# A change to a kernel

A Trainium2 kernel in raw Bass. Each change is traced through the code before it is run; then its result is given, and at the end why.

## The inputs

From the reference program:

~~~python
D_MODEL = 1024
BATCH = 1
SEQ = 128
DEPTH = 2
DEC_BATCH = 1
DEC_SEQ = 512
PAST_LEN = 128
GRID_W = 64
N_HEADS = 16
N_KV_HEADS = 4
HEAD_DIM = 64
GROUP = N_HEADS // N_KV_HEADS
Q_W = N_HEADS * HEAD_DIM
KV_W = N_KV_HEADS * HEAD_DIM
CONV_W = D_MODEL // 2
CONV_K = 3
IN_W = Q_W + 2 * KV_W + 3 * CONV_W + 2 * D_MODEL
N_EXPERTS = 16
EC_FACTOR = 2
D_EXPERT = 1024
Q_BLOCK = 128
AXIS_DIM = HEAD_DIM // 2
ROPE_THETA = 10000.0
EPS = 1e-6
kernel_name = "hybrid_conv_gqa_ec_diffusion_step"
_drawn_inputs = setup_inputs
def setup_inputs(seed: int = 0) -> dict:
    key = jax.random.key(seed)
    ks = jax.random.split(key, 24)
    f32 = jnp.float32
    nrm = lambda k, s, sc: (jax.random.normal(k, s, f32) * sc)
    return {
        'x_prompt': nrm(ks[0], (BATCH, SEQ, D_MODEL), 1.0),
        'x_sample': nrm(ks[1], (DEC_BATCH, DEC_SEQ, D_MODEL), 1.0),
        'cache_k': nrm(ks[2], (DEC_BATCH, DEPTH, PAST_LEN, N_KV_HEADS, HEAD_DIM), 1.0),
        'cache_v': nrm(ks[3], (DEC_BATCH, DEPTH, PAST_LEN, N_KV_HEADS, HEAD_DIM), 1.0),
        'c': nrm(ks[4], (DEC_BATCH, D_MODEL), 1.0),
        'c_ctx': nrm(ks[5], (D_MODEL,), 1.0),
        'w_mod': nrm(ks[6], (DEPTH, D_MODEL, 6 * D_MODEL), 0.5 * D_MODEL ** -0.5),
        'b_mod': nrm(ks[7], (DEPTH, 6 * D_MODEL), 0.02),
        'norm1': 1.0 + nrm(ks[8], (DEPTH, D_MODEL), 0.02),
        'norm2': 1.0 + nrm(ks[9], (DEPTH, D_MODEL), 0.02),
        'w_in': nrm(ks[10], (DEPTH, D_MODEL, IN_W), D_MODEL ** -0.5),
        'q_norm': 1.0 + nrm(ks[11], (DEPTH, HEAD_DIM), 0.02),
        'k_norm': 1.0 + nrm(ks[12], (DEPTH, HEAD_DIM), 0.02),
        'conv_w': nrm(ks[13], (DEPTH, CONV_K, CONV_W), CONV_K ** -0.5),
        'w_conv_out': nrm(ks[14], (DEPTH, CONV_W, D_MODEL), CONV_W ** -0.5),
        'w_attn_out': nrm(ks[15], (DEPTH, Q_W, D_MODEL), Q_W ** -0.5),
        'w_o': nrm(ks[16], (DEPTH, D_MODEL, D_MODEL), D_MODEL ** -0.5),
        'w_router': nrm(ks[17], (DEPTH, D_MODEL, N_EXPERTS), D_MODEL ** -0.5),
        'w_gate': nrm(ks[18], (DEPTH, N_EXPERTS, D_MODEL, D_EXPERT), D_MODEL ** -0.5),
        'w_up': nrm(ks[19], (DEPTH, N_EXPERTS, D_MODEL, D_EXPERT), D_MODEL ** -0.5),
        'w_down': nrm(ks[20], (DEPTH, N_EXPERTS, D_EXPERT, D_MODEL), D_EXPERT ** -0.5),
        'final_norm': 1.0 + nrm(ks[21], (D_MODEL,), 0.02),
    }
def setup_inputs(seed=0):
    import zlib
    import numpy as np
    out = dict(_drawn_inputs(seed))
    spreads = {}
    factors = {'cache_k': 8.0,
     'cache_v': 7.39,
     'norm1': 2.803,
     'norm2': 6.439,
     'q_norm': 8.0,
     'k_norm': 3.068,
     'final_norm': 2.751}
    for name, (base, spread) in spreads.items():
        noise = np.random.default_rng([zlib.crc32(name.encode()), seed]).standard_normal(out[name].shape)
        drawn = base * np.exp(spread * noise) if base else spread * noise
        out[name] = __import__('jax').numpy.asarray(drawn.astype(out[name].dtype))
    for name, factor in factors.items():
        out[name] = (out[name] * factor).astype(out[name].dtype)
    return out
~~~

## The kernel

This version passes the check below. Parts that the changes do not touch are left out, as marked.

~~~python
from contextlib import ExitStack, contextmanager
import numpy as np
import concourse.bass as bass
from concourse import mybir
F32 = mybir.dt.float32
F32R = mybir.dt.float32r
ALU = mybir.AluOpType
ACT = mybir.ActivationFunctionType
AX = mybir.AxisListType
ds = bass.ds
P = 128
D = 1024
KT = D // P
DEPTH = 2
LAT, CTX = 512, 128
T = LAT + CTX
NT = T // P
LT = LAT // P
H, KV, HD = 16, 4, 64
GRID_W = 64
QW, KVW, CW = H * HD, KV * HD, D // 2
E = 16
DE = 1024
CAP_L = 2 * LAT // E
CAP_C = 2 * CTX // E
SL = CAP_L + CAP_C
PAST = 128
EPS = 1e-6
KEYS = PAST + LAT + CTX
AXD = HD // 2
HALF = AXD // 2
UW = 256
U5 = NT * UW
OQ, OK_, OV = 0, QW, QW + KVW
OGB = QW + 2 * KVW
OGC, OXI = OGB + CW, OGB + 2 * CW
OGA = OGB + 3 * CW
OGT = OGA + D
U_Q, U_K, U_V, U_CONV, U_GATE, U_GT, U_AO, U_WO = 0, 4, 5, 6, 12, 20, 24, 28
UNITS = 32
RING = 6
HI = 4
KH = KT // 2
MOD_BLOCKS = DEPTH * 12
MOD_GROUPS = 2
MP = 2 * MOD_BLOCKS // MOD_GROUPS
EP = 12
PP = 2 * EP
EU = EP * E
POOL_LO = (3, 8, 13, 18)
DVE_LO = [m for m in range(PP) if m not in POOL_LO]
SIDES = 22
PIECES = [(w, b, kh) for b in range(2) for w in range(2) for kh in range(2)] + [(2, b, kh) for kh in range(2) for b in range(2)]
ITEMS = NT * H
class Signal:
    def __init__(self, sem, per_layer, before=0):
        self.sem, self.per_layer, self.before = sem, per_layer, before
    def at(self, layer, n):
        return layer * self.per_layer + (self.before + n)
class Chain:
    def __init__(self, eng, per_layer):
        self.eng, self.per_layer, self.n, self.base = eng, per_layer, 0, 0
    def next(self):
        self.n += 1
        return self.base + self.n
    @contextmanager
    def loop(self, count, body):
        first, base = self.n, self.base
        with self.eng.Fori(0, count) as i:
            self.base = base + i * body
            yield i
        assert self.n - first == body, f"loop body: {self.n - first} steps"
        self.n, self.base = first + count * body, base
    @contextmanager
    def layers(self):
        first = self.n
        with self.eng.Fori(0, DEPTH) as layer:
            self.base = layer * self.per_layer
            yield layer
        assert self.n - first == self.per_layer, f"layer: {self.n - first} steps"
        self.n, self.base = first + DEPTH * self.per_layer, 0
def build(nc, x_prompt, x_sample, cache_k, cache_v, c, c_ctx, w_mod, b_mod, norm1, norm2, w_in, q_norm,
# ... lines 83 to 85 left out
    with ctx:
        KB = 1024
        B0 = 16640
        def at(name, shape, dt, off):
            return nc.alloc_sbuf_tensor_at(name, shape, dt, offset=B0 + off)
# ... lines 91 to 94 left out
        def small(name, shape, dt=F32):
            t = at(name, shape, dt, bump[0])
            n = 4
            for s in shape[1:]:
                n *= s
            bump[0] += (n + 31) // 32 * 32
            assert bump[0] <= 44 * KB, bump
            return t
        ident = small("ident", [P, P])
        slot_ids = small("slot_ids", [P, SL])
        cosT = small("cosT", [P, LT, HD])
# ... lines 106 to 163 left out
        G = at("G", [P, KT, T], F32, 112 * KB)
# ... lines 165 to 184 left out
        affhi = at("affhi", [P, NT, E], F32R, 27 * KB + 640)
        afflo = at("afflo", [P, NT, E], F32R, 155 * KB + 256)
# ... lines 187 to 193 left out
        S = at("S", [P, NT, 2, SL], F32R, 152 * KB)
        Sg_lat = at("Sg_lat", [P, LT, 2, CAP_L], F32R, 165 * KB)
        Sg_ctx = at("Sg_ctx", [P, 2, CAP_C], F32R, 27 * KB + 512)
        ST = at("ST", [SL, 2, T], F32R, 156 * KB)
# ... lines 198 to 200 left out
        ps = nc.alloc_psum_tensor("ps", [P, 8 * 512], F32)
        def bank(b, n=1):
            return ps[:, 512 * b:512 * (b + n)]
# ... lines 204 to 214 left out
        side = [bank(6), bank(7)]
        def sem(name):
            return ctx.enter_context(nc.semaphore(name))
# ... lines 218 to 231 left out
        def sig(name, per_layer, before=0):
            return Signal(sem(name), per_layer, before)
# ... lines 234 to 242 left out
        ring_done = sig("ring_done", EU, 2 * MOD_BLOCKS + HI)
# ... lines 244 to 296 left out
        side_ready = sig("side_ready", SIDES * E // 2)
        side_taken = [sig(f"side_taken{s}", SIDES // 2 * E // 2, 1) for s in range(2)]
# ... lines 299 to 303 left out
        ym_ready = sig("ym_ready", 2 * E, 2)
        yhi_ready = sig("yhi_ready", 2 * E)
        ylo_ready = sig("ylo_ready", 2 * E)
        def f32(ap):
            return ap.bitcast(F32)
        block = ctx.enter_context(nc.Block())
        @block.sync
        def _(sp):
# ... lines 312 to 322 left out
            def mod_piece(n):
                layer, j, kh = n // 24, n % 24 // 2, n % 2
                src = w_mod[layer].rearrange("(k p) n -> p k n", p=P)
                sp.dma_start(ring[n % RING][:, :, :], src[:, KH * kh:KH * (kh + 1), 512 * j:512 * (j + 1)])\
                  .then_inc(ring_loaded[n % RING].sem, 16)
# ... lines 328 to 342 left out
                def unit(u, b, src):
                    sp.wait_ge(wlo_ready.sem, wlo_ready.at(layer, u - 1))
                    nk = src.shape[1]
                    sp.dma_start(raw[b][:, 0:nk, :], src).then_inc(raw_loaded[b].sem, 16)
# ... lines 347 to 398 left out
            for t in range(NT):
                sp.wait_ge(xn_ready.sem, xn_ready.at(DEPTH, t + 1))
                sp.dma_start(ys[:, t, :] if t < LT else y_prompt[0], x[:, t, :]).then_inc(out_stored, 16)
            sp.wait_ge(out_stored, 16 * NT)
        @block.gpsimd
        def _(pool):
            ch = Chain(pool, 5)
            def rsqrt(ap, n, done):
                pool.tensor_scalar(ap, ap, 1.0 / n, EPS, ALU.mult, ALU.add).then_inc(pool_chain, 1)
                pool.wait_ge(pool_chain, ch.next())
                pool.tensor_tensor(ap, ap, minus_half[:, 0:1].broadcast_to(list(ap.shape)), ALU.pow).then_inc(done, 1)
# ... lines 410 to 437 left out
        def _(act):
# ... lines 439 to 445 left out
            act.wait_ge(act_chain, 1)
            act.activation(sc4[:, :, 0:2], sc[:, :, :], ACT.Copy).then_inc(silu_c_ready, 1)
            with act.Fori(0, MOD_GROUPS) as i:
                for n in range(MP):
                    act.wait_ge(ring_loaded[n % RING].sem, i * (16 * MP // RING) + 16 * (n // RING + 1))
                    act.wait_ge(ring_done.sem, i * MP + (n + 1))
                    act.activation(ring_hi[n % HI][:, :, :], ring[n % RING][:, :, :], ACT.Copy).then_inc(ring_split_hi.sem, 1)
                    last = MP // 2 - 1
                    for j in (range(last - 2, last + 1) if n == MP - 1 else ((n - 5) // 2,) if n % 2 and n >= 5 else ()):
                        act.wait_ge(ring_done.sem, i * MP + (HI + 2 * j + 2))
                        act.wait_ge(mod_cols_done, i * (MP // 2) + (j + 1))
                        act.activation(mod_rows[j % 2][:, :], ps[0:4, 512 * (j % 2):512 * (j % 2 + 1)], ACT.Copy)                           .then_inc(mod_rows_ready, 1)
            def squares(layer, t, row):
                if t >= 2:
                    act.wait_ge(sq_ready.sem, sq_ready.at(layer, NT * row + t - 1))
                act.activation(tp[t % 2], x[:, t, :], ACT.Square, accum_out=ss[:, row, t:t + 1]).then_inc(sq_ready.sem, 1)
            with act.Fori(0, DEPTH) as layer:
                def split(h, b, nk=KT, raw=raw):
                    if raw is raw_ao:
                        act.wait_ge(raw_ao_loaded[b].sem, raw_ao_loaded[b].at(layer, 16))
                    else:
                        own = 0 if isinstance(h, int) and h > U_AO // 2 else 1
                        act.wait_ge(raw_loaded[b].sem, raw_loaded[b].at(layer, (h + own) * 16))
                    act.wait_ge(unit_done.sem, unit_done.at(layer, 2 * h + (b - 1)))
                    act.activation(whi[b][:, 0:nk, :], raw[b][:, 0:nk, :], ACT.Copy).then_inc(whi_ready.sem, 1)
                def take(h, b, out, func=ACT.Copy, acc=accc):
                    act.wait_ge(unit_done.sem, unit_done.at(layer, 2 * h + (b + 1)))
                    act.activation(out, acc[b], func).then_inc(acc_taken[b].sem, 1)
# ... lines 474 to 476 left out
                act.wait_ge(rows_ready.sem, rows_ready.at(layer, 1))
                act.activation(gbc[:, :, :].rearrange("p s d -> p (s d)"), bank(4, 4), ACT.Copy).then_inc(rows_taken.sem, 1)
                act.wait_ge(rows_ready.sem, rows_ready.at(layer, 2))
                act.activation(g2mix[0:64, :], ps[0:64, 2048:3072], ACT.Copy)
                act.activation(g2mix[64:SL, :], ps[64:SL, 3072:4096], ACT.Copy).then_inc(rows_taken.sem, 1)
                for t in range(NT):
                    act.wait_ge(h32_ready.sem, h32_ready.at(layer, t + 1))
                    act.activation(hThi[:, :, t * P:(t + 1) * P], hb1[t % 2][:, :, :], ACT.Copy).then_inc(hi_ready.sem, 1)
                split(0, 0)
                with act.Fori(0, 2) as i:
# ... lines 487 to 494 left out
                for hf in range(2):
# ... lines 496 to 503 left out
                    act.wait_ge(acc_taken[u % 2].sem, acc_taken[u % 2].at(layer, (u + 2) // 2 + 1))
                    act.activation(zhi[:, 2 * hf:2 * hf + 2, :], gcs[:, :, :], ACT.Copy).then_inc(zhi_ready.sem, 1)
                    if hf == 0:
                        split((u + 4) // 2, (u + 4) % 2)
# ... lines 508 to 524 left out
                for kt in range(7):
                    if kt < 6:
                        src = ck[:, :] if kt == 0 else k[:, kt - 1, :]
                        act.wait_ge(ktp_ready.sem, ktp_ready.at(layer, kt - 1))
                        act.activation(ksp[kt % 2][:, 0].bitcast(F32R), src.rearrange("p (v d) -> p v d", v=KV).unsqueeze(2).to_broadcast(
                            [P, KV, 2, HD]), ACT.Copy).then_inc(khi_ready.sem, 1)
                    if kt:
                        act.wait_ge(ktp_ready.sem, ktp_ready.at(layer, kt))
                        act.activation(kst[:, :, :, (kt - 1) * P:kt * P], tp[(kt - 1) % 2].rearrange("p (s v n) -> p s v n", s=2, v=KV),
                                       ACT.Copy).then_inc(kst_ready.sem, 1)
                def query_halves(t):
                    act.wait_ge(qt_ready.sem, qt_ready.at(layer, t * 4))
                    act.activation(qsp[:, :, 0, :].bitcast(F32R), q[:, ds(t, 1), :].rearrange("p o (h d) -> p (o h) d", h=H),
                                   ACT.Copy).then_inc(qhi_ready.sem, 1)
                query_halves(0)
                act.wait_ge(qt_ready.sem, qt_ready.at(layer, 1))
                act.wait_ge(s_ready.sem, s_ready.at(layer, -4))
                act.activation(qs[0][:, :, :].rearrange("p h n -> p (h n)"), qtp, ACT.Copy).then_inc(qs_ready.sem, 1)
                def attend(t, nk, more=True):
                    base = t * H
                    def queries(g):
                        act.wait_ge(qt_ready.sem, qt_ready.at(layer, t * 4 + (g + 1)))
                        act.wait_ge(s_ready.sem, s_ready.at(layer, base + (4 * g - 4)))
                        act.activation(qs[g % 2][:, :, :].rearrange("p h n -> p (h n)"), qtp, ACT.Copy).then_inc(qs_ready.sem, 1)
                    act.wait_ge(o_ready.sem, o_ready.at(layer, t * 2))
                    for j in range(H):
                        if j % 4 == 1 and j // 4 < 3:
                            queries(j // 4 + 1)
                        act.wait_ge(nmax_ready.sem, nmax_ready.at(layer, base + (j + 1)))
                        act.wait_ge(pt_ready.sem, pt_ready.at(layer, base + (j - 1)))
                        act.activation(prob[j % 2][:, 0:nk * P], scores[j % 2][:, 0:nk * P], ACT.Exp,
                                       bias=nmax[:, j % 2:j % 2 + 1], accum_out=rsum[:, j:j + 1]).then_inc(p_ready.sem, 1)
                        if j == 12 and more:
                            query_halves(t + 1)
                    if more:
                        queries(4)
                    act.wait_ge(otp_ready.sem, otp_ready.at(layer, t + 1))
                    act.activation(oThi[:, :, ds(t * P, P)], bank(2, 2).rearrange("p (k n) -> p k n", k=KT), ACT.Copy).then_inc(ohi_ready.sem, 1)
                with act.Fori(0, LT) as t:
                    attend(t, 5)
                attend(LT, 1, more=False)
                act.wait_ge(oT_ready.sem, oT_ready.at(layer, NT))
                split(U_AO // 2, 0, KT, raw_ao)
                for j in range(4):
                    split((U_AO + j + 1) // 2, (j + 1) % 2, KT, raw_ao if j == 0 else raw)
                    act.wait_ge(mrg_ready.sem, mrg_ready.at(layer, j + 1))
                    act.activation(mhi[:, 2 * j:2 * j + 2, :].rearrange("p a n -> p (a n)"), tw[:, :], ACT.Copy).then_inc(mhi_ready.sem, 1)
                for u in range(U_WO + 1, UNITS):
                    split(u // 2, u % 2)
                act.wait_ge(x_ready.sem, x_ready.at(layer, 1))
                for t in range(NT):
                    squares(layer, t, 1)
                for t in range(NT):
                    act.wait_ge(xn_ready.sem, xn_ready.at(layer, NT + t + 1))
                    act.activation(xnhi[:, t, :], xnb2[t % 2][:, :], ACT.Copy).then_inc(hi_ready.sem, 1)
                act.wait_ge(lgsub_ready.sem, lgsub_ready.at(layer, 1))
                copy2 = act.activation(lg[:, :, :], lg[:, :, :], ACT.Exp)
                copy2.then_inc(lgexp_ready.sem, 1)
                act.wait_ge(aff_ready.sem, aff_ready.at(layer, 1))
                act.activation(affhi[:, :, :], aff[:, :, :], ACT.Copy).then_inc(affhi_ready.sem, 1)
                with act.Fori(0, E // 2) as p:
                    for m in range(PP + 4):
                        for e, r in ((0, m), (1, m - EP)):
                            if r in (9, 12):
                                b = int(r == 12)
                                act.wait_ge(hidT_ready.sem, hidT_ready.at(layer, p * 4 + (2 * e + b + 1)))
                                act.activation(hidhi[:, 4 * b:4 * b + 4, :].rearrange("p a n -> p (a n)"), hidT_ps[b],
                                               ACT.Copy).then_inc(hidhi_ready.sem, 1)
                        if m == 10:
                            for e in range(2):
                                for b in range(2):
                                    n = 7 + 2 * e + b
                                    act.wait_ge(side_ready.sem, side_ready.at(layer, p * SIDES + (n + 1)))
                                    out = ST[:, e, 0:LAT] if b == 0 else ST[:, e, LAT:T]
                                    act.activation(out, side[n % 2][0:SL, 0:LAT if b == 0 else CTX], ACT.Copy)\
                                       .then_inc(side_taken[n % 2].sem, 1)
                        if m < PP:
                            act.wait_ge(ring_loaded[m % RING].sem, ring_loaded[m % RING].at(layer, p * 64 + 16 * (m // RING + 1)))
                            act.wait_ge(ring_done.sem, ring_done.at(layer, p * PP + (m + 1 - HI)))
                            act.activation(ring_hi[m % HI][:, :, :], ring[m % RING][:, :, :], ACT.Copy).then_inc(ring_split_hi.sem, 1)
                        if m == 3:
                            for n in range(4):
                                out = (xg_lat[:, :], xg_ctx[:, :])[n // 2][:, 512 * (n % 2):512 * (n % 2 + 1)]
                                act.wait_ge(side_ready.sem, side_ready.at(layer, p * SIDES + (n + 1)))
                                act.activation(out, side[n % 2][0:(P, 2 * CAP_C)[n // 2], :], ACT.Copy).then_inc(side_taken[n % 2].sem, 1)
                            act.wait_ge(side_ready.sem, side_ready.at(layer, p * SIDES + 6))
                            src = side[1].rearrange("p (k e c) -> p k e c", k=4, e=2)
                            for dd in range(4, KT):
                                ins = act.activation(xsel[:, dd, :, 0:CAP_L], src[:, dd % 4], ACT.Identity,
                                                     bias=modl[:, 24 + dd, 0:1], scale=A2[:, dd, 0:1])
                            ins.then_inc(side_taken[1].sem, 1)
                            act.wait_ge(side_taken[1].sem, side_taken[1].at(layer, p * (SIDES // 2) + 3))
                            for b in range(2):
                                act.wait_ge(xsel_ready.sem, xsel_ready.at(layer, p + 1))
                                act.activation(xhi[:, 4 * b:4 * b + 4], xsel[:, 4 * b:4 * b + 4], ACT.Copy).then_inc(xhi_ready.sem, 1)
                        for e, r in ((0, m), (1, m - EP)):
                            if r in (5, 9):
                                b = int(r == 9)
                                act.wait_ge(ring_done.sem, ring_done.at(layer, p * PP + (EP * e + 4 * b + 2)))
                                act.activation(hid[b][:, :], gate_ps[b], ACT.Silu).then_inc(silu_ready.sem, 1)
                            if r in (14, 15):
                                b = r - 14
                                act.wait_ge(ym_ready.sem, ym_ready.at(layer, p * 4 + (2 * e + b + 1)))
                                cols = slice(512 * b, 512 * (b + 1))
                                act.activation(yhi[:, e, cols], ym[:, e, cols], ACT.Copy).then_inc(yhi_ready.sem, 1)
            act.wait_ge(x_ready.sem, x_ready.at(DEPTH, 0))
            for t in range(NT):
                squares(DEPTH, t, 0)
        @block.tensor
        def _(pe):
# ... lines 635 to 638 left out
            pe.wait_ge(params_loaded, 160)
            pe.transpose(ps[:, 0:P], rowsA[:, :], ident[:, :])
            pe.transpose(ps[:, P:P + 40], rowsB[:, :], ident[0:40, 0:40]).then_inc(setup_tp, 1)
            pe.wait_ge(silu_c_ready, 2)
            with pe.Fori(0, MOD_GROUPS) as i:
                def mod_columns(j):
                    pe.wait_ge(mod_rows_ready, i * (MP // 2) + (j + 3))
                    for a in range(4):
                        ins = pe.matmul(ps[:, ds(i * (4 * MP) + (1024 + 2 * (4 * j + a)), 2)], mod_rows[j % 2][:, a * P:(a + 1) * P],
                                        sum_halves[:, :], start=True, stop=True)
                    ins.then_inc(mod_cols_done, 1)
                for j in range(MP // 2):
                    pe.wait_ge(mod_rows_ready, i * (MP // 2) + (j + 1))
                    for kh in range(2):
                        n = 2 * j + kh
                        pe.wait_ge(ring_split_lo.sem, i * MP + (n + 1))
                        for kk in range(KH):
                            for w in (ring_hi[n % HI], ring_lo[n % RING]):
                                ins = pe.matmul(ps[0:4, 512 * (j % 2):512 * (j % 2 + 1)], sc4[:, KH * kh + kk, :], w[:, kk, :],
                                                start=(n % 2 == 0 and kk == 0 and w is ring_hi[n % HI]),
                                                stop=(kh == 1 and kk == KH - 1 and w is ring_lo[n % RING]))
                        ins.then_inc(ring_done.sem, 1)
                    if j:
                        mod_columns(j - 1)
                mod_columns(MP // 2 - 1)
            with pe.Fori(0, DEPTH) as layer:
# ... lines 665 to 674 left out
                def transpose_tile(n, t, src):
                    pe.wait_ge(xn_ready.sem, xn_ready.at(layer, n * NT + t + 1))
                    if t >= 2:
                        pe.wait_ge(h32_ready.sem, h32_ready.at(layer, n * NT + t - 1))
                    for j in range(KT):
                        ins = pe.transpose(tp[t % 2][:, j * P:(j + 1) * P], src[:, j * P:(j + 1) * P], ident[:, :])
                    ins.then_inc(tp_ready.sem, 1)
                for t in range(NT):
                    transpose_tile(0, t, xnb1[t % 2])
                def columns(h, b, ahi, alo, nk=KT, k0=0):
                    pe.wait_ge(wlo_ready.sem, wlo_ready.at(layer, 2 * h + (b + 1)))
                    pe.wait_ge(acc_taken[b].sem, acc_taken[b].at(layer, h))
                    for a, pieces in ((0, ((0, 384), (384, T))), (1, ((0, 256), (256, T)))):
                        for kk in range(nk):
                            for n, (w, xx) in enumerate(((whi, ahi), (whi, alo), (wlo, ahi))):
                                for lo, hi in pieces:
                                    ins = pe.matmul(accc[b][:, a * T + lo:a * T + hi], w[b][:, kk, a * P:(a + 1) * P],
                                                    xx[:, k0 + kk, lo:hi], start=(kk == 0 and n == 0),
                                                    stop=(kk == nk - 1 and n == 2))
                    ins.then_inc(unit_done.sem, 1)
                def rows(h, b, ahi, alo):
                    pe.wait_ge(wlo_ready.sem, wlo_ready.at(layer, 2 * h + (b + 1)))
                    pe.wait_ge(acc_taken[b].sem, acc_taken[b].at(layer, h))
                    for t in range(NT):
                        for kk in range(KT):
                            for n, (w, xx) in enumerate(((whi, ahi), (wlo, ahi), (whi, alo))):
                                ins = pe.matmul(acc[b][:, t * UW:(t + 1) * UW], xx[:, kk, t * P:(t + 1) * P], w[b][:, kk, :],
                                                start=(kk == 0 and n == 0), stop=(kk == KT - 1 and n == 2))
                    ins.then_inc(unit_done.sem, 1)
# ... lines 704 to 729 left out
                def queries(t, g):
                    if g == 0:
                        pe.wait_ge(qsplit.sem, qsplit.at(layer, t + 1))
                    pe.wait_ge(qs_ready.sem, qs_ready.at(layer, t * 4 + g))
                    for h in range(4):
                        ins = pe.transpose(qtp[:, h * P:(h + 1) * P], qsp[:, 4 * g + h].rearrange("p a d -> p (a d)"), ident[:, :])
                    ins.then_inc(qt_ready.sem, 1)
# ... lines 737 to 812 left out
                for t in range(NT):
                    ins = pe.transpose(bank(7)[:, t * E:(t + 1) * E], work[:, t * P:(t + 1) * P], ident[0:E, 0:E])
                ins.then_inc(slotsT_ready.sem, 1)
                pe.wait_ge(lo_ready.sem, lo_ready.at(layer, 2 * NT))
                pe.sem_inc(waits_passed, 1)
                with pe.Fori(0, E // 2) as p:
                    def side_use(n):
                        pe.wait_ge(side_taken[n % 2].sem, side_taken[n % 2].at(layer, p * (SIDES // 2) + n // 2))
                        return side[n % 2]
                    pe.wait_ge(S_ready.sem, S_ready.at(layer, p + 1))
                    for n in range(4):
                        out = side_use(n)[0:(P, 2 * CAP_C)[n // 2], :]
                        cols = slice(512 * (n % 2), 512 * (n % 2 + 1))
                        tiles = (range(LT), (LT,))[n // 2]
                        for t in tiles:
                            for part in (xnhi, xnlo):
                                chosen = Sg_lat[:, t] if n < 2 else Sg_ctx[:, :, :]
                                ins = pe.matmul(out, chosen.rearrange("p e c -> p (e c)"), part[:, t, cols], start=(t == tiles[0] and part is xnhi),
                                                stop=(t == tiles[-1] and part is xnlo))
                        ins.then_inc(side_ready.sem, 1)
                    for b in range(2):
                        out = side_use(4 + b)
                        for j in range(4):
                            ins = pe.transpose(out[:, j * P:(j + 1) * P], xg_lat[:, (4 * b + j) * P:(4 * b + j + 1) * P], ident[:, :])
                        ins.then_inc(side_ready.sem, 1)
                    out = side_use(6)
                    pe.sem_inc(waits_passed, 1)
                    for j in range(KT):
                        ins = pe.transpose(out[:, j * 2 * CAP_C:(j + 1) * 2 * CAP_C], xg_ctx[:, j * P:(j + 1) * P],
                                           ident[0:2 * CAP_C, 0:2 * CAP_C])
                    ins.then_inc(side_ready.sem, 1)
                    for m in range(PP):
                        e, r = m // EP, m % EP
# ... lines 846 to 848 left out
                        if m in POOL_LO:
                            pe.wait_ge(pool_split_lo.sem, pool_split_lo.at(layer, p * len(POOL_LO) + (POOL_LO.index(m) + 1)))
                        else:
                            pe.wait_ge(ring_split_lo.sem, ring_split_lo.at(layer, p * len(DVE_LO) + (DVE_LO.index(m) + 1)))
                        if kh == 0:
                            free = (hidlo_ready, hid_ready, ym_ready)[w]
                            pe.wait_ge(free.sem, free.at(layer, p * 4 + (2 * e + b - 1)))
                        if w == 2 and b == 0:
                            pe.wait_ge(hidlo_ready.sem, hidlo_ready.at(layer, p * 4 + (2 * e + kh + 1)))
                        out = (gate_ps, up_ps, down_ps)[w][b]
                        for kk in range(KH):
                            k8 = KH * kh + kk
                            ahi, alo = (xhi[:, k8, e, :], xlo[:, k8, e, :]) if w < 2 else (hidhi[:, k8, :], hidlo[:, k8, :])
                            for n, (a, ww) in enumerate(((ahi, ring_hi[m % HI]), (ahi, ring_lo[m % RING]), (alo, ring_hi[m % HI]))):
                                ins = pe.matmul(out, a, ww[:, kk, :], start=(k8 == 0 and n == 0), stop=(k8 == KT - 1 and n == 2))
                        ins.then_inc(ring_done.sem, 1)
                        if r in (5, 8):
                            b = int(r == 8)
                            pe.wait_ge(hid_ready.sem, hid_ready.at(layer, p * 4 + (2 * e + b + 1)))
                            for j in range(4):
                                ins = pe.transpose(hidT_ps[b][:, j * SL:(j + 1) * SL], hid[b][:, j * P:(j + 1) * P],
                                                   ident[0:SL, 0:SL])
                            ins.then_inc(hidT_ready.sem, 1)
                        if m == 6:
                            for e in range(2):
                                for b in range(2):
                                    out = side_use(7 + 2 * e + b)
                                    for n, t in enumerate(range(LT) if b == 0 else (LT,)):
                                        ins = pe.transpose(out[0:SL, n * P:(n + 1) * P], f32(S[:, t, e, :]), ident[:, :])
                                    ins.then_inc(side_ready.sem, 1)
                            out = side_use(11)
                            for e in range(2):
                                for t in range(NT):
                                    for part in (affhi, afflo):
                                        ins = pe.matmul(out[0:SL, 2 * e:2 * e + 2], S[:, t, e, :], part[:, t, ds(p * 2, 2)],
                                                        start=(t == 0 and part is affhi), stop=(t == NT - 1 and part is afflo))
                            ins.then_inc(side_ready.sem, 1)
                    pe.wait_ge(side_taken[0].sem, side_taken[0].at(layer, p * (SIDES // 2) + 6))
                    for b in range(2):
                        pe.wait_ge(ylo_ready.sem, ylo_ready.at(layer, p * 4 + (3 + b)))
                        for t in range(NT):
                            out = side_use(12 + NT * b + t)
                            for n, (e, part) in enumerate(((0, yhi), (0, ylo), (1, yhi), (1, ylo))):
                                ins = pe.matmul(out[:, :], ST[:, e, t * P:(t + 1) * P], part[:, e, 512 * b:512 * (b + 1)],
                                                start=(n == 0), stop=(n == 3))
                            ins.then_inc(side_ready.sem, 1)
        @block.vector
        def _(dve):
            ch = Chain(dve, DVE_STEPS)
            for signal, n in ((wlo_ready, 2), (acc_taken[0], 1), (acc_taken[1], 1), (pts_ready, 1), (o_ready, 1),
                              (oT_ready, 1), (hid_ready, 2), (hidlo_ready, 2), (ym_ready, 2), (side_taken[0], 1), (side_taken[1], 1)):
                dve.sem_inc(signal.sem, n)
            dve.wait_ge(setup_tp, 1)
            dve.tensor_copy(colsA[:, :], ps[:, 0:P])
            dve.tensor_copy(colsB[:, :], ps[:, P:P + 40]).then_inc(cols_ready, 1)
            dve.wait_ge(cols_ready, 1)
            dve.wait_ge(silu_c_ready, 1)
            dve.memset(slotT[:, :, E:E + 2], -1.0)
            dve.tensor_tensor(sum_halves[:, :], ident[0:4, 0:2], ident[0:4, 2:4], ALU.add)
            dve.tensor_tensor(sc4[:, :, 2:4], sc[:, :, :], f32(sc4[:, :, 0:2]), ALU.subtract).then_inc(silu_c_ready, 1)
            with dve.Fori(0, MOD_GROUPS) as i:
# ... lines 910 to 919 left out
            with ch.layers() as layer:
                dve.tensor_copy(modl[:, :, :], mod[:, ds(layer * 48, 48), :]).then_inc(dve_chain, 1)
                dve.wait_ge(dve_chain, ch.next())
                dve.sem_inc(modl_ready.sem, 1)
                for A, n0, c0 in ((A1, 96, 8), (A2, 112, 32)):
                    g = colsA[:, ds(layer * 8 + n0, 8)].unsqueeze(2).to_broadcast([P, KT, 2])
                    dve.scalar_tensor_tensor(out=A[:, :, :], in0=modl[:, c0:c0 + 8, :], scalar=1.0, in1=g,
                                                     op0=ALU.add, op1=ALU.mult).then_inc(dve_chain, 1)
                    dve.wait_ge(dve_chain, ch.next())
                B1, B2 = modl[:, 0:8, :], modl[:, 24:32, :]
                def scale(n, t, xnb):
                    if t >= 2:
                        dve.wait_ge(tp_ready.sem, tp_ready.at(layer, n * NT + t - 1))
                        dve.wait_ge(lo_ready.sem, lo_ready.at(layer, n * NT + t - 1))
                    dve.tensor_scalar(xnb[t % 2][:, :], x[:, t, :], ss[:, n, t:t + 1], None, ALU.mult)\
                       .then_inc(xn_ready.sem, 1)
                def modulate(n, t, hb, A, B):
                    s = 0 if t < LT else 1
                    dve.wait_ge(tp_ready.sem, tp_ready.at(layer, n * NT + t + 1))
                    if n == 1 and t >= 2:
                        dve.wait_ge(logits_done.sem, logits_done.at(layer, t - 1))
                    wide = [P, KT, P]
                    dve.tensor_tensor(hb[t % 2][:, :, :], tp[t % 2].rearrange("p (k n) -> p k n", k=KT),
                                              A[:, :, s:s + 1].to_broadcast(wide), ALU.mult).then_inc(dve_chain, 1)
                    dve.wait_ge(dve_chain, ch.next())
                    dve.tensor_tensor(hb[t % 2][:, :, :], hb[t % 2][:, :, :], B[:, :, s:s + 1].to_broadcast(wide), ALU.add)\
                       .then_inc(h32_ready.sem, 1)
# ... lines 947 to 957 left out
                def split(h, b, nk=KT, raw=raw):
                    dve.wait_ge(whi_ready.sem, whi_ready.at(layer, 2 * h + (b + 1)))
                    dve.tensor_tensor(wlo[b][:, 0:nk, :], raw[b][:, 0:nk, :], f32(whi[b][:, 0:nk, :]), ALU.subtract)\
                       .then_inc(wlo_ready.sem, 1)
                def result(h, b, acc=accc):
                    dve.wait_ge(unit_done.sem, unit_done.at(layer, 2 * h + (b + 1)))
                    return acc[b]
# ... lines 965 to 967 left out
                def head_squares(src, nh, dst):
                    dve.tensor_tensor(t1[:, 0:nh * HD], src, src, ALU.mult).then_inc(dve_chain, 1)
                    dve.wait_ge(dve_chain, ch.next())
                    dve.tensor_reduce(dst, t1[:, 0:nh * HD].rearrange("p (h d) -> p h d", h=nh), AX.X, ALU.add).then_inc(dve_chain, 1)
                    dve.wait_ge(dve_chain, ch.next())
# ... lines 973 to 1084 left out
                def query_halves(t):
                    dve.wait_ge(qhi_ready.sem, qhi_ready.at(layer, t + 1))
                    dve.tensor_tensor(qsp[:, :, 1, :], q[:, ds(t, 1), :].rearrange("p o (h d) -> p (o h) d", h=H),
                                      qsp[:, :, 0, :], ALU.subtract).then_inc(qsplit.sem, 1)
                query_halves(0)
                def attend(t, nk, more=True):
                    base = t * H
                    def normalise(half):
                        hs = slice(8 * half, 8 * half + 8)
                        dve.wait_ge(p_ready.sem, p_ready.at(layer, base + (8 * half + 8)))
                        dve.reciprocal(rinv[:, hs], rsum[:, hs]).then_inc(dve_chain, 1)
                        dve.wait_ge(dve_chain, ch.next())
                        dve.wait_ge(pv_done.sem, pv_done.at(layer, base + (8 * half + 8)))
                        if half == 0:
                            dve.wait_ge(otp_ready.sem, otp_ready.at(layer, t))
                        dve.tensor_tensor(ot[:, 512 * half:512 * (half + 1)].rearrange("p (h d) -> p h d", h=8),
                                          pso.rearrange("p (h d) -> p h d", h=8),
                                          rinv[:, hs].unsqueeze(2).to_broadcast([P, 8, HD]), ALU.mult).then_inc(o_ready.sem, 1)
# ... lines 1103 to 1120 left out
                    dve.tensor_tensor(oTlo[:, :, ds(t * P, P)], bank(2, 2).rearrange("p (k n) -> p k n", k=KT),
                                      f32(oThi[:, :, ds(t * P, P)]), ALU.subtract).then_inc(oT_ready.sem, 1)
                with ch.loop(LT, 2) as t:
                    attend(t, 5)
# ... lines 1125 to 1199 left out
                dve.wait_ge(dve_chain, ch.next())
                for lo, hi, off in ((0, LAT, 0.0), (LAT, T, float(CAP_L))):
                    dve.tensor_tensor_scan(cum[:, lo:hi], affT[:, lo:hi], affT[:, lo:hi], 0.0, ALU.add, ALU.max).then_inc(dve_chain, 1)
                    dve.wait_ge(dve_chain, ch.next())
# ... lines 1204 to 1211 left out
                def selection(pair):
                    for t in range(NT):
                        ins = dve.tensor_tensor(S[:, t], slotT[:, t, ds(pair * 2, 2)].unsqueeze(2).to_broadcast([P, 2, SL]),
                                                slot_ids[:, :].unsqueeze(1).to_broadcast([P, 2, SL]), ALU.is_equal)
                    dve.tensor_tensor(Sg_lat[:, :, :, :],
                                      slotT[:, 0:LT, ds(pair * 2, 2)].unsqueeze(3).to_broadcast([P, LT, 2, CAP_L]),
                                      slot_ids[:, 0:CAP_L].unsqueeze(1).unsqueeze(1).to_broadcast([P, LT, 2, CAP_L]), ALU.is_equal)
                    ins = dve.tensor_tensor(Sg_ctx[:, :, :], slotT[:, LT, ds(pair * 2, 2)].unsqueeze(2).to_broadcast([P, 2, CAP_C]),
                                            slot_ids[:, CAP_L:SL].unsqueeze(1).to_broadcast([P, 2, CAP_C]), ALU.is_equal)
                    ins.then_inc(S_ready.sem, 1)
                selection(0)
                with ch.loop(E // 2, PAIR_STEPS) as p:
                    def side_result(n):
                        dve.wait_ge(side_ready.sem, side_ready.at(layer, p * SIDES + (n + 1)))
                        return side[n % 2]
                    def tokens():
                        src = side_result(4).rearrange("p (k e c) -> p k e c", k=4, e=2)
                        for dd in range(4):
                            ins = dve.tensor_scalar(xsel[:, dd, :, 0:CAP_L], src[:, dd], A2[:, dd, 0:1], B2[:, dd, 0:1],
                                                    ALU.mult, ALU.add)
                        ins.then_inc(side_taken[0].sem, 1)
                    def context_tokens():
                        src = side_result(6)[:, 0:KT * 2 * CAP_C].rearrange("p (k e c) -> p k e c", k=KT, e=2)
                        wide = [P, KT, 2, CAP_C]
                        xc = xsel[:, :, :, CAP_L:SL]
                        dve.tensor_tensor(xc, src, A2[:, :, 1:2].unsqueeze(3).to_broadcast(wide), ALU.mult).then_inc(side_taken[0].sem, 1)
                        dve.wait_ge(side_taken[0].sem, side_taken[0].at(layer, p * (SIDES // 2) + 4))
                        dve.tensor_tensor(xc, xc, B2[:, :, 1:2].unsqueeze(3).to_broadcast(wide), ALU.add).then_inc(xsel_ready.sem, 1)
                    def add_sum(n):
                        b, t = n // NT, n % NT
                        xv = x[:, t, 512 * b:512 * (b + 1)]
                        dve.tensor_tensor(xv, xv, side_result(12 + n), ALU.add).then_inc(side_taken[n % 2].sem, 1)
                    for m in range(PP + 5):
                        if m == PP + 4:
                            add_sum(0)
                            add_sum(1)
                        for e, r in ((1, m - EP), (0, m)):
                            if r in (6, 10):
                                b = int(r == 10)
                                dve.wait_ge(silu_ready.sem, silu_ready.at(layer, p * 4 + (2 * e + b + 1)))
                                dve.wait_ge(ring_done.sem, ring_done.at(layer, p * PP + (EP * e + 4 * b + 4)))
                                dve.tensor_tensor(hid[b][:, :], hid[b][:, :], up_ps[b], ALU.mult).then_inc(hid_ready.sem, 1)
                            if r in (9, 12):
                                b = int(r == 12)
                                dve.wait_ge(hidhi_ready.sem, hidhi_ready.at(layer, p * 4 + (2 * e + b + 1)))
                                hh = slice(4 * b, 4 * b + 4)
                                dve.tensor_tensor(hidlo[:, hh, :].rearrange("p a n -> p (a n)"), hidT_ps[b],
                                                  f32(hidhi[:, hh, :].rearrange("p a n -> p (a n)")), ALU.subtract)\
                                   .then_inc(hidlo_ready.sem, 1)
                            if r in (15, 16):
                                b = r - 15
                                cols = slice(512 * b, 512 * (b + 1))
                                dve.wait_ge(yhi_ready.sem, yhi_ready.at(layer, p * 4 + (2 * e + b + 1)))
                                dve.tensor_tensor(ylo[:, e, cols], ym[:, e, cols], f32(yhi[:, e, cols]), ALU.subtract)\
                                   .then_inc(ylo_ready.sem, 1)
                            if r in (14, 15):
                                b = r - 14
                                cols = slice(512 * b, 512 * (b + 1))
                                dve.wait_ge(ring_done.sem, ring_done.at(layer, p * PP + (EP * e + 11 + b)))
                                dve.scalar_tensor_tensor(out=ym[:, e, cols], in0=down_ps[b], scalar=vals[:, 3 * e:3 * e + 1],
                                                         in1=g2mix[0:SL, cols], op0=ALU.mult, op1=ALU.mult).then_inc(ym_ready.sem, 1)
                        if m in DVE_LO:
                            dve.wait_ge(ring_split_hi.sem, ring_split_hi.at(layer, p * PP + (m + 1)))
                            dve.tensor_tensor(ring_lo[m % RING][:, :, :], ring[m % RING][:, :, :], f32(ring_hi[m % HI][:, :, :]),
                                              ALU.subtract).then_inc(ring_split_lo.sem, 1)
                        if m == 1:
                            tokens()
                            context_tokens()
                            for b in range(2):
                                dve.wait_ge(xhi_ready.sem, xhi_ready.at(layer, p * 2 + (b + 1)))
                                kk = slice(4 * b, 4 * b + 4)
                                dve.tensor_tensor(xlo[:, kk], xsel[:, kk], f32(xhi[:, kk]), ALU.subtract).then_inc(xlo_ready.sem, 1)
                        if m == 10:
                            dve.tensor_copy(vals[:, :], side_result(11)[0:SL, 0:4]).then_inc(side_taken[1].sem, 1)
                        if m == 12:
                            selection(p + 1)
                    for n in range(2, 2 * NT):
                        add_sum(n)
                dve.wait_ge(side_taken[1].sem, side_taken[1].at(layer, SIDES // 2 * E // 2))
                dve.sem_inc(x_ready.sem, 1)
            dve.wait_ge(fn_loaded, 16)
            dve.wait_ge(rstd_ready.sem, rstd_ready.at(DEPTH, 1))
            for t in range(NT):
                dve.scalar_tensor_tensor(out=x[:, t, :], in0=x[:, t, :], scalar=ss[:, 0, t:t + 1], in1=gbc[:, 0, :],
                                         op0=ALU.mult, op1=ALU.mult).then_inc(xn_ready.sem, 1)
DVE_STEPS = 113
PAIR_STEPS = 0
_INS = ["x_prompt", "x_sample", "cache_k", "cache_v", "c", "c_ctx", "w_mod", "b_mod", "norm1", "norm2", "w_in", "q_norm",
        "k_norm", "conv_w", "w_conv_out", "w_attn_out", "w_o", "w_router", "w_gate", "w_up", "w_down", "final_norm"]
_OUTS = [((1, CTX, D), "float32"), ((1, LAT, D), "float32"), ((1, DEPTH, CTX, KV, HD), "float32"),
         ((1, DEPTH, CTX, KV, HD), "float32")]
def constants():
    pos = np.arange(LAT)
    inv = (10000.0 ** (-np.arange(HALF, dtype=np.float32) / HALF)).astype(np.float32)
    cos, sin = np.zeros((LAT, 2, 2, HALF), np.float32), np.zeros((LAT, 2, 2, HALF), np.float32)
    for a, p in enumerate((pos // GRID_W, pos % GRID_W)):
        ang = p.astype(np.float32)[:, None] * inv[None, :]
        cos[:, a, :, :] = np.cos(ang)[:, None, :]
        sin[:, a, 0, :] = -np.sin(ang)
        sin[:, a, 1, :] = np.sin(ang)
    slots = np.broadcast_to(np.arange(SL, dtype=np.float32), (P, SL)).copy()
    return {"ident": np.eye(P, dtype=np.float32), "slots": slots, "cos": cos.reshape(LAT, HD), "sin": sin.reshape(LAT, HD)}
def kernel(**inputs):
    import concourse.bacc as _bacc
# ... lines 1316 to 1319 left out
    for name, a in [(n, np.ascontiguousarray(inputs[n])) for n in _INS] + list(constants().items()):
        arrays[f"in_{name}_dram"] = a
        args.append(nc.dram_tensor(f"in_{name}_dram", a.shape, _mybir.dt.from_np(a.dtype), kind="ExternalInput").ap())
    for i, (shape, dtype) in enumerate(_OUTS):
        args.append(nc.dram_tensor(f"out_{i}_dram", shape, _mybir.dt.from_np(np.dtype(dtype)), kind="ExternalOutput").ap())
# ... lines 1325 to 1328 left out
~~~

## The check

Each version is built for the chip and then run in the instruction-level simulator with its race detector on. The run must end, and the outputs must be finite and agree with the reference within bounds. A version can fail by a data race, a semaphore race, a deadlock, NaN or inf, wrong values, a read of memory that it has not written, or a refusal by the build. The simulator fills memory that was never written with NaN and refuses most reads of bytes that still belong to an earlier tile.

## Change 1, to the kernel above

~~~diff
--- before.py
+++ after.py
@@ -49,6 +49,7 @@
 EU = EP * E
 POOL_LO = (3, 8, 13, 18)
 DVE_LO = [m for m in range(PP) if m not in POOL_LO]
+TURNED = ((9, 12), (9, 11))
 SIDES = 22
 PIECES = [(w, b, kh) for b in range(2) for w in range(2) for kh in range(2)] + [(2, b, kh) for kh in range(2) for b in range(2)]
 ITEMS = NT * H
@@ -585,19 +586,19 @@
                 with act.Fori(0, E // 2) as p:
                     for m in range(PP + 4):
                         for e, r in ((0, m), (1, m - EP)):
-                            if r in (9, 12):
-                                b = int(r == 12)
+                            if r in TURNED[e]:
+                                b = TURNED[e].index(r)
                                 act.wait_ge(hidT_ready.sem, hidT_ready.at(layer, p * 4 + (2 * e + b + 1)))
                                 act.activation(hidhi[:, 4 * b:4 * b + 4, :].rearrange("p a n -> p (a n)"), hidT_ps[b],
                                                ACT.Copy).then_inc(hidhi_ready.sem, 1)
-                        if m == 10:
-                            for e in range(2):
-                                for b in range(2):
-                                    n = 7 + 2 * e + b
-                                    act.wait_ge(side_ready.sem, side_ready.at(layer, p * SIDES + (n + 1)))
-                                    out = ST[:, e, 0:LAT] if b == 0 else ST[:, e, LAT:T]
-                                    act.activation(out, side[n % 2][0:SL, 0:LAT if b == 0 else CTX], ACT.Copy)\
-                                       .then_inc(side_taken[n % 2].sem, 1)
+                        if m in (9, 10):
+                            e = m - 9
+                            for b in range(2):
+                                n = 7 + 2 * e + b
+                                act.wait_ge(side_ready.sem, side_ready.at(layer, p * SIDES + (n + 1)))
+                                out = ST[:, e, 0:LAT] if b == 0 else ST[:, e, LAT:T]
+                                act.activation(out, side[n % 2][0:SL, 0:LAT if b == 0 else CTX], ACT.Copy)\
+                                   .then_inc(side_taken[n % 2].sem, 1)
                         if m < PP:
                             act.wait_ge(ring_loaded[m % RING].sem, ring_loaded[m % RING].at(layer, p * 64 + 16 * (m // RING + 1)))
                             act.wait_ge(ring_done.sem, ring_done.at(layer, p * PP + (m + 1 - HI)))
@@ -869,20 +870,22 @@
                                 ins = pe.transpose(hidT_ps[b][:, j * SL:(j + 1) * SL], hid[b][:, j * P:(j + 1) * P],
                                                    ident[0:SL, 0:SL])
                             ins.then_inc(hidT_ready.sem, 1)
-                        if m == 6:
-                            for e in range(2):
-                                for b in range(2):
-                                    out = side_use(7 + 2 * e + b)
-                                    for n, t in enumerate(range(LT) if b == 0 else (LT,)):
-                                        ins = pe.transpose(out[0:SL, n * P:(n + 1) * P], f32(S[:, t, e, :]), ident[:, :])
-                                    ins.then_inc(side_ready.sem, 1)
-                            out = side_use(11)
-                            for e in range(2):
-                                for t in range(NT):
-                                    for part in (affhi, afflo):
-                                        ins = pe.matmul(out[0:SL, 2 * e:2 * e + 2], S[:, t, e, :], part[:, t, ds(p * 2, 2)],
-                                                        start=(t == 0 and part is affhi), stop=(t == NT - 1 and part is afflo))
-                            ins.then_inc(side_ready.sem, 1)
+                        if m in (5, 6):
+                            for b in range(2):
+                                out = side_use(7 + 2 * (m - 5) + b)
+                                for n, t in enumerate(range(LT) if b == 0 else (LT,)):
+                                    ins = pe.transpose(out[0:SL, n * P:(n + 1) * P], f32(S[:, t, m - 5, :]), ident[:, :])
+                                ins.then_inc(side_ready.sem, 1)
+                        if m in (8, 9):
+                            c = 2 * (m - 8)
+                            if m == 8:
+                                side_use(11)
+                            for t in range(NT):
+                                for part in (affhi, afflo):
+                                    ins = pe.matmul(side[1][0:SL, c:c + 2], S[:, t, m - 8, :], part[:, t, ds(p * 2, 2)],
+                                                    start=(t == 0 and part is affhi), stop=(t == NT - 1 and part is afflo))
+                            if m == 9:
+                                ins.then_inc(side_ready.sem, 1)
                     pe.wait_ge(side_taken[0].sem, side_taken[0].at(layer, p * (SIDES // 2) + 6))
                     for b in range(2):
                         pe.wait_ge(ylo_ready.sem, ylo_ready.at(layer, p * 4 + (3 + b)))
@@ -1251,8 +1254,8 @@
                                 dve.wait_ge(silu_ready.sem, silu_ready.at(layer, p * 4 + (2 * e + b + 1)))
                                 dve.wait_ge(ring_done.sem, ring_done.at(layer, p * PP + (EP * e + 4 * b + 4)))
                                 dve.tensor_tensor(hid[b][:, :], hid[b][:, :], up_ps[b], ALU.mult).then_inc(hid_ready.sem, 1)
-                            if r in (9, 12):
-                                b = int(r == 12)
+                            if r in TURNED[e]:
+                                b = TURNED[e].index(r)
                                 dve.wait_ge(hidhi_ready.sem, hidhi_ready.at(layer, p * 4 + (2 * e + b + 1)))
                                 hh = slice(4 * b, 4 * b + 4)
                                 dve.tensor_tensor(hidlo[:, hh, :].rearrange("p a n -> p (a n)"), hidT_ps[b],
@@ -1268,6 +1271,8 @@
                                 b = r - 14
                                 cols = slice(512 * b, 512 * (b + 1))
                                 dve.wait_ge(ring_done.sem, ring_done.at(layer, p * PP + (EP * e + 11 + b)))
+                                if e == 0 and b == 0:
+                                    dve.wait_ge(side_taken[1].sem, side_taken[1].at(layer, p * (SIDES // 2) + 6))
                                 dve.scalar_tensor_tensor(out=ym[:, e, cols], in0=down_ps[b], scalar=vals[:, 3 * e:3 * e + 1],
                                                          in1=g2mix[0:SL, cols], op0=ALU.mult, op1=ALU.mult).then_inc(ym_ready.sem, 1)
                         if m in DVE_LO:
@@ -1281,9 +1286,9 @@
                                 dve.wait_ge(xhi_ready.sem, xhi_ready.at(layer, p * 2 + (b + 1)))
                                 kk = slice(4 * b, 4 * b + 4)
                                 dve.tensor_tensor(xlo[:, kk], xsel[:, kk], f32(xhi[:, kk]), ALU.subtract).then_inc(xlo_ready.sem, 1)
-                        if m == 10:
+                        if m == 12:
                             dve.tensor_copy(vals[:, :], side_result(11)[0:SL, 0:4]).then_inc(side_taken[1].sem, 1)
-                        if m == 12:
+                        if m == 13:
                             selection(p + 1)
                     for n in range(2, 2 * NT):
                         add_sum(n)
~~~

### Trace

1. The hunks, in order.
 - A new module constant `TURNED = ((9, 12), (9, 11))`.
 - ACT: the `hidhi` copy of expert `e` uses `TURNED[e]`, so (e=1, b=1) moves from m=24 to m=23. The `ST` copies (side uses 7 to 10) are spread over m=9 (e=0) and m=10 (e=1).
 - PE: the S transposes are spread over m=5 (uses 7, 8) and m=6 (uses 9, 10). The affinity matmuls (use 11, bank 7) move to m=8 (columns 0:2) and m=9 (columns 2:4), with one `side_ready` at m=9.
 - DVE: `hidlo` follows `TURNED`. A wait on `side_taken[1]` is added before the first `ym`.
 - DVE: the `vals` copy moves from m=10 to m=12 and `selection(p + 1)` from m=12 to m=13.

2. Names. `TURNED` is defined at module level with two entries, and e is 0 or 1. At r=12, `(9, 12).index(12)` is 1; at r=11, `(9, 11).index(11)` is 1. ACT sets `e = m - 9`, but the later loops rebind `e`. In PE, `c` becomes local and hides the input `c`; no printed PE line reads that input. After m=5, 6, 8 or 9 the clobbered `b` is not read again in the same trip. Lines 846 to 848, which set w, b and kh, are left out.

3. Side counts. `side_taken` has before=1, matched by DVE's initial `sem_inc`, and 11 uses per side per pair. At p=0, layer 0, `side_use(7)` waits `side_taken[1]` >= 1+3, meaning uses 1, 3 and 5 taken, all by ACT at m=3. `side_use(8)` needs side 0 at 1+4: uses 0 and 2 by ACT, 4 and 6 by DVE at m=1. `side_use(9)` needs 1+4 on side 1, use 7, taken by ACT at m=9. `side_use(10)` needs 1+5 on side 0, use 8. `side_use(11)` needs 1+5 on side 1, use 9, taken by ACT at m=10. `side_ready` is raised as 8, 9 (m=5), 10, 11 (m=6), 12 (m=9), the same order as ACT and DVE consume. At p=3 all shift by 33 or 66, and at p=7 by 77 or 154; 8*22 = 176 remains `side_ready`'s per-layer total.

4. Can PE at m=6 and ACT at m=9 wait on each other? PE at m=6 needs use 7 taken. ACT reaches m=9 after splitting 8, whose `ring_done` wait needs pieces 0 to 4. At m=9 it first waits for the first `hidT_ready`, raised by PE after piece 5; that needs `hid_ready` from DVE m=6, hence the Silu at ACT m=5. Then uses 7 and 8 need only PE m=5. All of that precedes PE's use 9, so ACT frees side 1 and PE goes on. ACT splits 9 (piece 5 done), issues the second Silu (pieces 0 to 5), and at m=10 waits for uses 9 and 10 from PE m=6. No cycle.

5. Can PE at m=8 stall? Piece 8 needs `hidlo` b=0: DVE m=9, fed by ACT's `hidhi` at the top of m=9. The transpose for b=1 needs `hid_ready`: DVE m=10, fed by ACT's Silu at the end of m=9 and pieces 0 to 7. Then `side_use(11)` needs ACT m=10 to take use 9, which rests on PE m=6. ACT m=10 does not need piece 8 or 9 before that take. Closed.

6. Does DVE at m=12 block something PE needs to reach m=9? The `vals` copy waits for `side_ready` 12. PE m=9 needs low part 9, written at DVE m=9, and the previous pair's `ym`. PE piece 10 needs `hidlo` b=1, which DVE issues at the top of m=12, and low part 12 is also issued above `vals`. Thus the wait holds back nothing that feeds it.

7. Is use 11 whole when read? Twelve `side_ready` increments in the pair include the one on the last m=9 matmul. The Trainium skill (TensorE) says matmuls start and complete in program order, so the m=8 columns are finished too. In bank 7 the m=8 group closes after 10 matmuls before m=9 opens its own with `start`. The PSUM page says first_mm clears bits and not data, so columns 0:2 survive. The intervening piece 9 writes `down_ps`, not a side bank. No side use lies between m=8 and m=9, and ACT has released bank 7 already.

8. Are S, `Sg_lat` and `Sg_ctx` overwritten too soon? `selection(p + 1)` at m=13 follows DVE's wait for `side_ready` 12, which lies behind the last S read at PE m=9 and the gather matmuls. For p=7 the slice is `slotT[:, t, 16:18]`, filled by the memset to -1. S ends at 152 KB + 3200 bytes, below `afflo` at 155 KB + 256; `ST` starts at 156 KB. `affhi` at 27 KB + 640 starts where `Sg_ctx` (128 bytes) ends. The later affinity reads therefore meet no new overlap among the printed tensors.

9. Is `vals` ready at m=14? The copy is now only two trips ahead, and the DRAIN does not make a same-engine read-after-write safe, as the VectorE page warns. The new wait asks `side_taken[1]` >= 1+11p+6. Uses 1, 3, 5, 7 and 9 give five, and the sixth is the copy's own increment. Use 13 is taken only by DVE after that, so no other increment can meet the value. The e=1 read at m=26 comes later on the same queue. At p+1 the rewrite at m=12 follows the previous `ym` instructions; their results fed `yhi`, `ylo` and PE's sum matmuls, which precede the awaited `side_ready`.

10. `ST` rewritten at ACT m=9. The prior pair's readers are PE's closing sums. ACT's wait for use 7 of the new pair is behind those matmuls in PE order. The end of the pair needs `side_taken[0]` at 6, use 10, issued last of the four ACT copies, so `ST` is complete before the sums; the fourth comes after use 9 on the same in-order queue.

11. The earlier turn at m=23. ACT waits for `hidT_ready` 4, raised by PE after piece 20. That needs `hid_ready` from DVE m=22, the Silu from ACT's end of m=21, and pieces through 19. Piece 20 also needs `hidlo` b=0 from m=21. None depends on split 23. DVE does `hidlo` at m=23 after `hidhi_ready` 4, and PE piece 22 then passes; low part 22 was issued at m=22. The old readers of `hidhi[:, 4:8]` and `hidlo[:, 4:8]` were pieces 10 and 11, finished before piece 20's transposes. The order e1b0 then e1b1 keeps the counts.

12. Operands are the former ones: 2-column matmul outputs on 80 partitions, transposes into bank 6 or 7, one PSUM operand for the DVE copy. `PAIR_STEPS` stays 0 because the new wait uses no `ch.next()`.

13. No fault is found. The riskiest new access is the split write of bank 7 at m=8 and m=9, closed by `if m == 9: ins.then_inc(side_ready.sem, 1)` with DVE's `side_result(11)`; next is the `vals` read, closed by the added wait at 6. The left-out lines are a small remaining risk. The forecast is a pass.

Verdict before the run: it passes the check (chance of passing: 91 in 100).

### Result

The version passed the check.

## Why change 1 passed

A near version failed with a data race:

~~~text
RaceCondition: Single-core race (core 0)
READ(vals_84) without proper synchronization with prior op WRITE(vals_84) which is DVE instruction #535, but this READ is only synchronized with DVE instructions through #533.
Prior Instruction I-7478 : DVE TensorCopy wait:S[side_ready]>=R[DVE_tmp_7475] out=[dt.float32@vals_84_set:[[4, 80], [1, 4]]] in=[dt.float32@ps_set+3584:[[4096, 80], [1, 4]]]  update:S[side_taken1]++1
[cut]
~~~

From that version to this one:

~~~diff
--- before.py
+++ after.py
@@ -50,4 +50,5 @@
 POOL_LO = (3, 8, 13, 18)
 DVE_LO = [m for m in range(PP) if m not in POOL_LO]
+TURNED = ((9, 12), (9, 11))
 SIDES = 22
 PIECES = [(w, b, kh) for b in range(2) for w in range(2) for kh in range(2)] + [(2, b, kh) for kh in range(2) for b in range(2)]
@@ -586,6 +587,6 @@
                     for m in range(PP + 4):
                         for e, r in ((0, m), (1, m - EP)):
-                            if r in (9, 12):
-                                b = int(r == 12)
+                            if r in TURNED[e]:
+                                b = TURNED[e].index(r)
                                 act.wait_ge(hidT_ready.sem, hidT_ready.at(layer, p * 4 + (2 * e + b + 1)))
                                 act.activation(hidhi[:, 4 * b:4 * b + 4, :].rearrange("p a n -> p (a n)"), hidT_ps[b],
@@ -1254,6 +1255,6 @@
                                 dve.wait_ge(ring_done.sem, ring_done.at(layer, p * PP + (EP * e + 4 * b + 4)))
                                 dve.tensor_tensor(hid[b][:, :], hid[b][:, :], up_ps[b], ALU.mult).then_inc(hid_ready.sem, 1)
-                            if r in (9, 12):
-                                b = int(r == 12)
+                            if r in TURNED[e]:
+                                b = TURNED[e].index(r)
                                 dve.wait_ge(hidhi_ready.sem, hidhi_ready.at(layer, p * 4 + (2 * e + b + 1)))
                                 hh = slice(4 * b, 4 * b + 4)
@@ -1271,4 +1272,6 @@
                                 cols = slice(512 * b, 512 * (b + 1))
                                 dve.wait_ge(ring_done.sem, ring_done.at(layer, p * PP + (EP * e + 11 + b)))
+                                if e == 0 and b == 0:
+                                    dve.wait_ge(side_taken[1].sem, side_taken[1].at(layer, p * (SIDES // 2) + 6))
                                 dve.scalar_tensor_tensor(out=ym[:, e, cols], in0=down_ps[b], scalar=vals[:, 3 * e:3 * e + 1],
                                                          in1=g2mix[0:SL, cols], op0=ALU.mult, op1=ALU.mult).then_inc(ym_ready.sem, 1)
~~~

The weak point is `vals`. The copy now runs at DVE m=12, and the first `ym` reads it at m=14. Between them only the added `dve.wait_ge(side_taken[1].sem, side_taken[1].at(layer, p * (SIDES // 2) + 6))` proves that the copy has finished. Its value is 1 + 11p + 6: uses 1, 3, 5, 7 and 9, then the copy's own increment. Side 1's next increment comes from DVE's later `add_sum(1)`.

The near version lacks that wait. Its message names the `vals_84` write as DVE #535, with the read synchronized only through #533. At m=12 the printed order is the `hidlo` subtraction, the `ring_lo` subtraction, then the copy, so #533 is likely the `hidlo` one. The chain fits. The read waits for `ring_done` through piece 10, and PE's piece 10 waited for `hidlo_ready` with b=1.

Before the change the copy stood at m=10, ahead of that `hidlo` instruction, so the same chain covered it. The rule comes from the message, and the VectorE page of the Trainium skill agrees: queue order and the DRAIN do not make a same-engine read-after-write safe. The `TURNED` edits move only the expert 1, b=1 turn from m=24 to m=23 and do not touch this pair. What the unguarded read gives on a chip is not run.

The trace in hindsight. The forecast was right. Step 9 decided it: it saw the copy only two trips ahead of its reader, refused to count queue order, and recounted the added wait to 1 + 11p + 6. Step 13 ranked the split bank 7 write first and `vals` second; the near run shows the `vals` wait is necessary. The pass settles, for the simulator, the deadlock doubts of steps 4 to 6 and 11, and the split group of step 7. Step 2 left `w`, `b` and `kh` to unprinted lines, and step 13 kept that as a small risk.

To carry over. When a same-engine producer is moved later, find which instruction the reader's cross-engine waits really prove complete; if the producer now comes after it, the reader needs a wait that proves the producer complete, such as one on the producer's own increment as here, or an explicit drain.
